# A change to a kernel

A Trainium2 kernel in raw Bass. Each change is traced through the code before it is run; then its result is given, and at the end why.

## The inputs

From the reference program:

~~~python
D_MODEL = 2048
BATCH = 1
SEQ = 256
DEPTH = 2
N_A_LAYERS = DEPTH // 2
N_B_LAYERS = DEPTH - N_A_LAYERS
CONV_WIDTH = 3
D_FF = ((8 * D_MODEL // 3 + 255) // 256) * 256
DIFF_HEADS = D_MODEL // 256
DIFF_HEAD_DIM = D_MODEL // DIFF_HEADS // 2
V_HEAD_DIM = 2 * DIFF_HEAD_DIM
QK_WIDTH = DIFF_HEADS * 2 * DIFF_HEAD_DIM
V_WIDTH = DIFF_HEADS * V_HEAD_DIM
ROT_DIM = DIFF_HEAD_DIM // 4
ROPE_THETA = 500000.0
Q_BLOCK = 128
DEEPNORM_ALPHA = (2.0 * DEPTH) ** 0.25
DEEPNORM_BETA = (8.0 * DEPTH) ** -0.25
LN_EPS = 1e-5
SUBLN_EPS = 1e-5
EPS = 1e-6
DSW_HEADS = 8
DSW_HEAD_DIM = D_MODEL // 16
DSW_WIDTH = DSW_HEADS * DSW_HEAD_DIM
DSW_PATTERNS = ((128, 1), (512, 4), (2048, 16))
DSW_BLOCK = 128
GLA_HEADS = 4
GLA_DK = D_MODEL // 16
GLA_DV = D_MODEL // 8
GLA_QK_WIDTH = GLA_HEADS * GLA_DK
GLA_WIDTH = GLA_HEADS * GLA_DV
GLA_RANK = 16
GLA_TAU = 16.0
S5_WIDTH = D_MODEL // 2
S5_GROUP = 16
S5_GROUPS = S5_WIDTH // S5_GROUP
S5_STATE = 64
S5_DT_MIN = 1e-3
CHUNK = 64
def setup_inputs(seed=0):
    out = dict(first_inputs(seed))
    for name, value in second_inputs(seed + 1).items():
        if name != "x":
            out[name + "_2"] = value
    return out
def setup_inputs(seed=0):
    import zlib
    import numpy as np
    out = dict(_drawn_inputs(seed))
    spreads = {}
    factors = {'b_subln_g': 3.703, 's5_b_glu_2': 3.266}
    for name, (base, spread) in spreads.items():
        noise = np.random.default_rng([zlib.crc32(name.encode()), seed]).standard_normal(out[name].shape)
        drawn = base * np.exp(spread * noise) if base else spread * noise
        out[name] = __import__('jax').numpy.asarray(drawn.astype(out[name].dtype))
    for name, factor in factors.items():
        out[name] = (out[name] * factor).astype(out[name].dtype)
    return out
~~~

## The kernel

This version passes the check below. Parts that the changes do not touch are left out, as marked.

~~~python
import math
from collections import deque
from contextlib import ExitStack
import numpy as np
import concourse.bass as bass
from concourse import mybir
F32 = mybir.dt.float32
BF16 = mybir.dt.bfloat16
I32 = mybir.dt.int32
ALU = mybir.AluOpType
ACT = mybir.ActivationFunctionType
AX = mybir.AxisListType
# ... lines 13 to 35 left out
CONST, NCONST = columns([("ident", 128), ("rope", 32), ("freq", 1), ("eps5", 1), ("eps6", 1), ("one", 1),
                         ("halfpi", 1), ("zero", 1), ("mask", 384), ("dmask", 384), ("dcount", 384),
                         ("lmask", 1024), ("time", 256)])
# ... lines 39 to 42 left out
def constants():
# ... lines 44 to 65 left out
    put("mask", np.concatenate([np.zeros((128, 128)), tri, tri], 1))
# ... lines 67 to 75 left out
    put("lmask", lm.reshape(128, 1024))
# ... lines 77 to 109 left out
    def add(name, w, col, width=512, rows=None):
# ... lines 111 to 161 left out
def two_block_model(nc, A, out):
    ctx = ExitStack()
    with ctx:
        def sb(name, shape, dt=F32):
            return ctx.enter_context(nc.sbuf_tensor(name, shape, dt))
        def sem(name):
            return ctx.enter_context(nc.semaphore(name))
# ... lines 169 to 184 left out
        PSG = [ctx.enter_context(nc.psum_tensor(f"PSG{i}", [128, 4, T], F32)) for i in range(2)]
        PB = ctx.enter_context(nc.psum_tensor("PB", [128, 4, 512], F32))
        d_in, d_pos, d_s5c, d_gw, d_cwst, d_csst, d_cwld = (
            sem(n) for n in ("d_in", "d_pos", "d_s5c", "d_gw", "d_cwst", "d_csst", "d_cwld"))
        d_x = [sem(f"d_x{g}") for g in range(4)]
        d_w = [sem(f"d_w{i}") for i in range(RF)]
        d_out = [sem(f"d_out{i}") for i in range(2)]
        d_bt = [sem(f"d_bt{i}") for i in range(2)]
        d_rot = [sem(f"d_rot{i}") for i in range(2)]
        s_hi, s_lo, s_mm = sem("s_hi"), sem("s_lo"), sem("s_mm")
        s_evac = [sem("s_evac0"), sem("s_evac1")]
        s_xh, s_xl = sem("s_xh"), sem("s_xl")
        a_own, v_own, g_own = sem("a_own"), sem("v_own"), sem("g_own")
        s_yh, s_yl = sem("s_yh"), sem("s_yl")
        s_conv, s_gs, s_hf, s_hh, s_hl = (sem(n) for n in ("s_conv", "s_gs", "s_hf", "s_hh", "s_hl"))
        s_sums, s_sumrd, s_cen, s_cmean, s_sq, s_tile, s_half = (
            sem(n) for n in ("s_sums", "s_sumrd", "s_cen", "s_cmean", "s_sq", "s_tile", "s_half"))
        s_msq, s_var, s_sqrt, s_nrm = (sem(n) for n in ("s_msq", "s_var", "s_sqrt", "s_nrm"))
        s_ang, s_trig, s_lamp, s_lams, s_lame = (sem(n) for n in ("s_ang", "s_trig", "s_lamp", "s_lams", "s_lame"))
        s_rot, s_rope, s_score, s_ss, s_max, s_exp, s_aa, s_tr, s_at = (
            sem(n) for n in ("s_rot", "s_rope", "s_score", "s_ss", "s_max", "s_exp", "s_aa", "s_tr", "s_at"))
        s_pv, s_of, s_norm, s_ln, s_rms, s_nout, s_nhi, s_nlo = (
# ... lines 207 to 215 stand in the diff
        s_gam, s_game, s_fg, s_kd, s_sg, s_glu = (
            sem(n) for n in ("s_gam", "s_game", "s_fg", "s_kd", "s_sg", "s_glu"))
        s_store = sem("s_store")
        groups, stage, chunks = weight_groups(A)
        def evac(gi):
            return s_evac[gi % 2], gi // 2 + 1
        def done(gi):
            return groups[gi]["first"] + len(groups[gi]["rows"])
        def cn(name, a=0, n=None):
            lo, hi = CONST[name]
            return CN[:, lo + a:hi if n is None else lo + a + n]
        def pr(name, a=0, n=1):
            lo = PARAM[name][0]
            return PR[:, lo + a:lo + a + n]
        def bc(ap, n):
            return ap.unsqueeze(1).broadcast_to([128, n, ap.shape[-1]])
        def bcl(ap, n):
            return ap.unsqueeze(2).broadcast_to([ap.shape[0], ap.shape[1], n])
# ... lines 234 to 253 left out
        def rowwise(ps):
            return ps[:, :, :].rearrange("p a b -> p (a b)").rearrange("p (t n) -> p t n", n=512)
# ... lines 256 to 303 left out
        GLA = dict(E=(scr(15360, 8, T), scr(11264, 8, T)), MS=scr(17408, 1024), RED=scr(18432, 384),
                   OF=scr(20736, 2, T), OQ=scr(21248, 2, T), SS=scr(18816, 2, 384), PP=scr(19584, 2, 384),
                   SM=scr(21760, 64), H=4, nv=2, ones=ONE_256, norm="gla_norm", q=QB, k=KB, b=BB, v=VB,
                   dst=YR[:, 8:16, :], base=0, norms=8, pv=8)
        XN0 = [GLA["E"][0][:, 0:4, :], GLA["E"][0][:, 4:8, :]]
# ... lines 309 to 311 left out
        R = 14336
        BT, CW = scr(R, 2, 2, 128), scr(R + 512, 1280)
# ... lines 314 to 319 left out
        HGRN = dict(E=(scr(R, 8, T), scr(R + 3968, 8, T)), MS=scr(R + 2048, 1024), RED=scr(R + 3072, 384),
                    OF=scr(R + 3456, 1, T), OQ=scr(R + 3712, 1, T), H=8, nv=1, ones=ONE_128, norm="hgrn_norm",
                    q=QH, k=KD1, b=BD, v=VI, dst=QH, base=4, norms=12, pv=20)
# ... lines 323 to 354 left out
        def gpsimd_program():
# ... lines 356 to 359 left out
            nc.gpsimd.memset(CX[:, :, 0:2], 0.0).then_inc(s_ones, 1)
            nc.gpsimd.wait_ge(s_xl, x_ready(3)[-1][1])
            for i, name in enumerate(("s5_cT_re", "s5_cT_im")):
                nc.gpsimd.dma_start(CT[i].rearrange("p a b -> p (a b)"), A[name]).then_inc(d_s5c, 16)
            t = own.mark(nc.gpsimd.memset(TCW, 0.0))
            nc.gpsimd.wait_ge(s_cp, 1)
            for j in range(8):
                if j:
                    nc.gpsimd.wait_ge(d_cwst, 16 * j)
                for r in range(2):
                    for e in range(2):
                        to = TCW[:, 640 * r:640 * r + 640].rearrange("p (q s) -> p q s", s=160)
                        nc.gpsimd.wait_ge(g_own, t)
                        t = own.mark(nc.gpsimd.tensor_copy(to[64 * e:64 * e + 64, :, 16 * e:16 * e + 16],
                                                           CP[r][64 * e:64 * e + 64, 4 * j:4 * j + 4, :]))
                nc.gpsimd.wait_ge(g_own, t)
                nc.gpsimd.dma_start(CWD[j], TCW).then_inc(d_cwst, 16)
            for n in range(16):
                nc.gpsimd.wait_ge(s_rot5, n + 1)
                nc.gpsimd.dma_start(CSD[n], TCS).then_inc(d_csst, 16)
            nc.gpsimd.wait_ge(s_xl, x_ready(4)[0][1])
            nc.gpsimd.dma_start(GW[0:16, :], A["gla_w_gate"]).then_inc(d_gw, 16)
# ... lines 382 to 387 stand in the diff
            nc.gpsimd.wait_ge(s_xl, x_ready(5)[-1][1])
            t = own.mark(nc.gpsimd.memset(ONES, 1.0))
            nc.gpsimd.wait_ge(g_own, t)
            nc.gpsimd.memset(ONES.rearrange("p (m w) -> p m w", w=128)[:, :, 0:1], 0.0).then_inc(s_ones, 1)
            def b_load(j):
                for r, name in enumerate(("s5_bT_re", "s5_bT_im")):
                    nc.gpsimd.dma_start(BT[:, j % 2, r, :], A[name][:, 128 * j:128 * j + 128]).then_inc(d_bt[j % 2], 16)
            def rotation_load(n):
                nc.gpsimd.dma_start(CS[n % 2].rearrange("p a b -> p (a b)"), CSD[n]).then_inc(d_rot[n % 2], 16)
            b_load(0)
            b_load(1)
            nc.gpsimd.dma_start(CW, CWD[0]).then_inc(d_cwld, 16)
            rotation_load(0)
            rotation_load(1)
            for n in range(16):
                if n % 2 == 0 and n // 2 + 2 < 8:
                    nc.gpsimd.wait_ge(s_bu, n + 2)
                    b_load(n // 2 + 2)
                if n < 14:
                    nc.gpsimd.wait_ge(s_xs, n + 1)
                    rotation_load(n + 2)
# ... lines 409 to 414 stand in the diff
            def mm(o, lhsT, rhs, start, stop):
                return nc.tensor.matmul(o, lhsT, rhs, start=start, stop=stop, skip_group_check=True)
            def free(*banks):
                for b in banks:
                    if b in bank_free:
                        nc.tensor.wait_ge(*bank_free[b])
            def gemm(gi, xh, xl, ready=None, row_major=False, rate=1, before=None, tail=None):
                g = groups[gi]
                ps = PSG[gi % 2]
                psr = rowwise(ps)
                if gi >= 2:
                    nc.tensor.wait_ge(*evac(gi - 2))
                seen = None
                for c, k0 in enumerate(g["rows"]):
                    i = g["first"] + c
                    rows = chunks[i][2]
                    h, l = (shaped(r, i % RB, rows, g["width"]) for r in (WH, WL))
                    if before:
                        before(c)
                    nc.tensor.wait_ge(s_lo, i + 1)
                    nk = rows // 128
                    if tail and c == len(g["rows"]) - 1:
                        for _ in range(rate):
                            side.step()
                        for m in range(4):
                            cs = slice(m * 128, m * 128 + 128)
                            for kk in range(nk):
                                k = k0 // 128 + kk
                                for n, (a, b) in enumerate(((h, xh), (h, xl), (l, xh))):
                                    last = mm(ps[:, m, :], a[:, kk, cs], b[k], False, kk == nk - 1 and n == 2)
                            if m == 3:
                                last.then_inc(s_mm, 1)
                            tail(m, last)
                        break
                    for kk in range(nk):
# ... lines 450 to 455 left out
                        if g["width"] == 16:
                            for n, (a, b) in enumerate(((h, xh), (h, xl), (l, xh))):
                                last = mm(ps[0:16, 0, :], a[:, kk, :], b[k], st and n == 0, sp and n == 2)
                        elif row_major:
                            for m in range(2):
                                cs = slice(m * 128, m * 128 + 128)
                                for n, (a, b) in enumerate(((xh, h), (xh, l), (xl, h))):
                                    last = mm(psr[:, m, :], a[k][:, cs], b[:, kk, :], st and n == 0, sp and n == 2)
                        else:
                            for m in range(4):
                                cs = slice(m * 128, m * 128 + 128)
                                for n, (a, b) in enumerate(((h, xh), (h, xl), (l, xh))):
                                    last = mm(ps[:, m, :], a[:, kk, cs], b[k], st and n == 0 and m % 2 == 0,
# ... lines 469 to 471 left out
                    last.then_inc(s_mm, 1)
                    for _ in range(max(1, rate - 1)):
                        side.step()
            def sum_features(n, bank, first, last):
                nc.tensor.wait_ge(s_sums, n + 1)
                mm(PB[:, bank, 0:T], ONE_D[:, :], SUMS[:, n % 2, :], first, last).then_inc(s_sumrd, 1)
            def sum_tiles(bank, src, first, last):
                for n in range(src.shape[1]):
                    t = mm(PB[:, bank, 0:T], ONE_D[:, :], src[:, n, :], first and n == 0,
                           last and n == src.shape[1] - 1)
                return t
            def layer_stats(L, g):
                if g == 0:
                    yield from idle(5)
                    sum_features(6 * L, 0, True, False)
                    yield
                if g == 1:
                    yield from idle(5)
                    sum_features(6 * L + 1, 0, False, True)
                    yield from idle(8)
                    sum_features(6 * L + 2, 1, True, False)
                    yield from idle(6)
                    sum_features(6 * L + 3, 1, False, False)
                    yield
                if g == 2:
                    yield from idle(3)
                    sum_features(6 * L + 4, 2, True, False)
                    yield from idle(5)
                    sum_features(6 * L + 5, 1, False, False)
                    yield
            def layer_residual(L, name, SQ, xh, xl, ready, rate, before=None):
                def tail(m, last):
                    if m == 1:
                        last.then_inc(s_half, 1)
# ... lines 506 to 521 left out
            def idle(n):
                for _ in range(n):
                    yield
# ... lines 525 to 539 left out
            nc.tensor.wait_ge(s_ones, 1)
# ... lines 541 to 543 left out
            def lambda_sums():
# ... lines 545 to 548 left out
                mm(PB[:, 3, 0:2], ONE_128[:, :], ASM[:, 36:38], True, True).then_inc(s_lams, 1)
# ... lines 550 to 558 left out
            bank_free[3] = (s_lame, 1)
            def rotate(r, dst, gi):
                nc.tensor.wait_ge(*evac(gi))
                free(0)
                for m in range(2):
                    t = mm(PB[0:32, m, :], CN[0:32, CONST["rope"][0]:CONST["rope"][1]],
                           dst[0:32, 2 * m:2 * m + 2, :], True, True)
                t.then_inc(s_rot, 1)
                bank_free[0] = (s_rope, r + 1)
                yield
                yield
            def scores(n, q, k, pair):
                free(0)
                for c, a in enumerate(pair):
                    mm(PB[:, c, 0:256], q[:, a, 128:256], k[:, a, :], True, True)
                    t = mm(PB[:, c, 256:384], q[:, a, 0:128], k[:, a, 0:128], False, True)
                t.then_inc(s_score, 1)
                bank_free[0] = (s_ss, n + 1)
                yield
                yield
            def turn(n, a, ready):
                nc.tensor.wait_ge(*ready)
                free(2)
                nc.tensor.transpose(PB[:, 2, 0:128], a[:, 256:384], cn("ident"))
                nc.tensor.transpose(PB[:, 2, 128:256], a[:, 0:128], cn("ident"))
                nc.tensor.transpose(PB[:, 2, 256:384], a[:, 128:256], cn("ident")).then_inc(s_tr, 1)
                bank_free[2] = (s_at, n + 1)
                yield
                yield
            def weighted(v, col, nv, at):
                free(3)
                for e in range(nv):
                    c = slice(col + 128 * e, col + 128 * e + 128)
                    mm(PB[:, 3, T * e:T * e + T], v[:, 0, c], at[:, 0:256], e == 0, False)
                    t = mm(PB[:, 3, T * e + 128:T * e + T], v[:, 1, c], at[:, 256:384], False, True)
                t.then_inc(s_pv, 1)
            def head_norm(n, nv, ones, OQ):
                bank_free[3] = (s_of, n + 1)
                yield
                nc.tensor.wait_ge(s_of, n + 1)
                free(2)
                for e in range(nv):
                    t = mm(PB[:, 2, 0:T], ones[:, :], OQ[:, e, :], e == 0, e == nv - 1)
                t.then_inc(s_norm, 1)
                bank_free[2] = (s_ln, n + 1)
# ... lines 604 to 630 left out
                    side.until(pairs[j - 2])
                side.add(rotate(2 * j, KA[j % 2], gk))
                gemm(gq, xh, xl, rate=3)
                pairs.append(side.add(heads(j, rotate(2 * j + 1, QA[j % 2], gq))))
            for j, gi in enumerate(stage["v"]):
                gemm(gi, xh, xl, row_major=True, rate=3)
                outs.append(side.add(outputs(j)))
            layer_residual(2, "b_out", SQB, columns_of(YH1), columns_of(YL1), [(s_nlo, k // 2 + 1) for k in range(NT)], 4,
                           lambda c: side.until(outs[c]))
            ffn(1)
            for g in range(4):
                nc.tensor.wait_ge(s_sq, 20 + g + 1)
                sum_tiles(1, SQF[g % 2], g == 0, g == 3).then_inc(s_tile, 1)
            def gla_heads(P):
                H, nv, base = P["H"], P["nv"], P["base"]
                q, k, E, RED = P["q"], P["k"], P["E"], P["RED"]
                def head(h):
                    n = base + h
                    kk, qq, e = k[:, h, :], q[:, h, :], E[h % 2]
# ... lines 650 to 661 stand in the diff
                            bank_free[2] = (s_xc, n + 1)
                        yield
                        yield
# ... lines 665 to 671 stand in the diff
                def finish(h):
                    yield from head_norm(P["norms"] + h, nv, P["ones"], P["OQ"])
                    yield
                for _ in range(5):
                    yield
                last = iter(())
                for h in range(H):
                    for _ in head(h):
                        next(last, None)
                        yield
                    for _ in last:
                        yield
                    last = finish(h)
                yield from last
            def gla_decay():
                nc.tensor.wait_ge(d_gw, 16)
                nc.tensor.wait_ge(*evac(stage["glow"][0]))
                for n in range(4):
                    t = mm(PB[:, n // 2, T * (n % 2):T * (n % 2) + T], GW[0:16, 128 * n:128 * n + 128], GL[0:16, :],
                           n % 2 == 0, True)
                t.then_inc(s_decp, 1)
                bank_free[0] = (s_gabs, 1)
# ... lines 694 to 696 left out
            def gla():
# ... lines 698 to 701 left out
                yield from gla_heads(GLA)
            def dilated():
                for gi in stage["ka"] + stage["qa"]:
                    nc.tensor.wait_ge(*evac(gi))
                for h in range(0, 8, 2):
                    yield from scores(8 + h // 2, QD0, KD0, (h, h + 1))
                    yield
                    for c in range(2):
                        yield
                        yield
                        yield from turn(8 + h + c, GLA["PP"][:, c, :], (s_aa, 8 + h // 2 + 1))
# ... lines 713 to 718 left out
                        bank_free[3] = (s_dil, h + c + 1)
# ... lines 720 to 751 left out
            def s5():
                nc.tensor.wait_ge(*evac(stage["u"][0]))
                nc.tensor.wait_ge(*evac(stage["u"][1]))
                def product(n):
                    j = n // 2
                    nc.tensor.wait_ge(d_bt[j % 2], 32 * (j // 2 + 1))
                    free(0)
                    for r in range(2):
                        for c in range(2):
                            q = (2 * n + c) % 4
                            rows = slice(32 * q, 32 * q + 32)
                            t = mm(PB[:, c, T * r:T * r + T], BT[rows, j % 2, r, :], U[rows, j, :], r == 0, True)
                    t.then_inc(s_bu, 1)
                    bank_free[0] = (s_br, n + 1)
                product(0)
                yield
                for n in range(16):
# ... lines 769 to 775 left out
                    nc.tensor.wait_ge(s_xs, n + 1)
                    nc.tensor.wait_ge(d_cwld, 16 * (j + 1))
                    free(2)
                    for c in range(2):
                        q = (i0 + c) % 4
                        for i, (r, z) in enumerate(((0, XS[:, 0, c, :]), (1, P2[:, 0, c, :]))):
                            last = mm(PB[:, 2, 0:T], CW[:, 640 * r + 128 * q:640 * r + 128 * q + 128], z,
                                      q == 0 and i == 0, q == 3 and i == 1)
                    last.then_inc(s_yb, 1)
                    if n % 2:
                        bank_free[2] = (s_ty, j + 1)
# ... lines 787 to 791 left out
            def hgrn():
# ... lines 793 to 797 left out
                yield from gla_heads(HGRN)
# ... lines 799 to 824 left out
        def scalar_program():
# ... lines 826 to 829 left out
            def hi(i):
# ... lines 831 to 834 left out
                act(shaped(WH, i % RB, rows, g["width"]), shaped(WF, i % RF, rows, g["width"]),
                    ACT.Copy).then_inc(s_hi, 1)
# ... lines 837 to 849 left out
            def keep(gi, dst, rate, func=ACT.Copy, scale=1.0, row_major=False):
                ps = gemm(gi, rate=rate)
                nc.scalar.wait_ge(s_mm, done(gi))
                act(dst, rowwise(ps) if row_major else ps[:, :, :], func, scale=scale).then_inc(s_evac[gi % 2], 1)
            def idle(n):
                for _ in range(n):
                    yield
            def layer_stats(L, g, SQ, gi):
                if g == 0:
                    yield
                if g == 1:
                    yield from idle(5)
                    nc.scalar.wait_ge(s_sumrd, 6 * L + 2)
                    act(STAT[:, 0, :], PB[:, 0, 0:T], ACT.Copy, scale=2.0).then_inc(s_cmean, 1)
# ... lines 864 to 866 left out
                    yield from idle(4)
# ... lines 868 to 870 left out
                if g == 2:
# ... lines 872 to 875 left out
                    act(ROOT[:, L:L + 1], cn("one"), ACT.Sqrt)
# ... lines 877 to 902 left out
            def layer_norm(L, SQ=None):
                m, s = STAT[:, 0, :], STAT[:, 1, :]
                nc.scalar.wait_ge(s_tile, 2 * L + 1)
                act(m, PB[:, 2, 0:T], ACT.Copy).then_inc(s_cmean, 1)
                act(s, PB[:, 2, 0:T], ACT.Square).then_inc(s_msq, 1)
                nc.scalar.wait_ge(s_var, L + 1)
                act(STAT[:, 2, :], STAT[:, 2, :], ACT.Sqrt, bias=cn("eps5")).then_inc(s_sqrt, 1)
                for p, (a, n) in enumerate(EAGER if SQ is None else GROUPS):
# ... lines 911 to 916 left out
                    if SQ is None:
                        act(XH[:, a:a + n, :], x, ACT.Copy).then_inc(s_xh, 1)
# ... lines 919 to 922 left out
            def rms_norm(k, XN):
                side.drain()
                nc.scalar.wait_ge(s_tile, 12 + k)
                act(STAT[:, 3, :], PB[:, 1, 0:T], ACT.Sqrt, bias=cn("eps6")).then_inc(s_sqrt, 1)
                if XN:
                    for p, (a, n) in enumerate(EAGER):
                        nc.scalar.wait_ge(s_nrm, 3 * PIECES + 4 + PIECES * k + p + 1)
                        act(XH[:, a:a + n, :], XN[p % 2][:, 0:n, :], ACT.Copy).then_inc(s_xh, 1)
            def head_norm(n, nv, eps, OF, OQ, pv, of_free):
                o = PB[:, 3, 0:nv * T].rearrange("p (a b) -> p a b", b=T)
                nc.scalar.wait_ge(s_pv, pv)
                if of_free:
                    nc.scalar.wait_ge(*of_free)
                act(OF[:, 0:nv, :], o, ACT.Copy)
                if n:
                    nc.scalar.wait_ge(s_norm, n)
                act(OQ[:, 0:nv, :], o, ACT.Square).then_inc(s_of, 1)
# ... lines 940 to 944 left out
                act(STAT[:, 3, :], PB[:, 2, 0:T], ACT.Ln, bias=cn(eps)).then_inc(s_ln, 1)
# ... lines 946 to 955 left out
            def gated(parts):
                for n, hi_ in parts:
                    nc.scalar.wait_ge(s_gy, n)
                    y, h = hi_
                    act(h, y, ACT.Copy).then_inc(s_gh, 1)
                    yield
            for g in range(4):
                nc.scalar.wait_ge(d_x[g], 16)
                act(four(XH, g), tiles(g), ACT.Copy).then_inc(s_xh, 1)
                if g < RF:
                    hi_to(g)
            for j in range(4):
                gb, gc, ga = stage["mix"][3 * j:3 * j + 3]
                ps = gemm(gb)
# ... lines 970 to 972 left out
                act(CB, ps[:, :, :], ACT.Copy).then_inc(s_evac[gb % 2], 1)
# ... lines 974 to 976 left out
                act(four(YH0, j), YF, ACT.Copy).then_inc(s_yh, 1)
# ... lines 978 to 980 left out
            def ffn(l):
                for j in range(11):
                    for part, dst, free_at in ((0, GA, s_gs), (1, UA, s_hf)):
                        gi = stage[f"up{l}"][2 * j + part]
                        ps = gemm(gi)
# ... lines 986 to 988 left out
                        for n in range(4):
                            f = NF * part + 4 * j + n
                            t = act(dst[:, n, :], ps[:, n, :], ACT.Identity, bias=pr("f_bias", 88 * l + f),
# ... lines 992 to 999 left out
                        else:
                            nc.scalar.wait_ge(s_hf, 11 * l + j + 1)
                            act(four(HH, j), HF, ACT.Copy).then_inc(s_hh, 1)
                layer_residual(1 + 2 * l, f"down{l}", SQF, 2)
                layer_norm(1 + 2 * l, SQF if l else None)
            def attention_tables():
# ... lines 1006 to 1011 left out
                act(COS, TRT[:, 2, :], ACT.Sin, bias=cn("halfpi"), scale=-1.0).then_inc(s_trig, 1)
# ... lines 1013 to 1015 left out
                act(ASM[:, 38:40], PB[:, 3, 0:2], ACT.Exp, scale=128.0).then_inc(s_lame, 1)
# ... lines 1017 to 1019 left out
            def diff_scores(h):
# ... lines 1021 to 1029 left out
                act(AT8[:, h, :], PB[:, 2, 0:384], ACT.Copy).then_inc(s_at, 1)
                yield
            def heads(j):
                yield from idle(3)
                yield from diff_scores(2 * j)
                yield from diff_scores(2 * j + 1)
            def outputs(j):
                for h in (2 * j, 2 * j + 1):
# ... lines 1038 to 1040 left out
                    act(YH1[:, 2 * h:2 * h + 2, :], ATT["OF"], ACT.Copy).then_inc(s_nhi, 1)
                    yield
            pairs, outs = [], []
            for j in range(4):
                gk, gq = stage["kq"][2 * j:2 * j + 2]
                ps = gemm(gk, rate=3)
# ... lines 1047 to 1050 left out
                act(KA[j % 2], ps[:, :, :], ACT.Copy).then_inc(s_evac[gk % 2], 1)
                side.add(idle(2))
# ... lines 1053 to 1059 left out
            def s5_tables():
# ... lines 1061 to 1070 left out
                act(cs, tmp2, ACT.Sin, bias=cn("halfpi"), scale=-1.0).then_inc(s_tab, 1)
                yield from idle(11)
                for n in range(16):
                    yield
                    yield
                    nc.scalar.wait_ge(s_ang5, n + 1)
                    if n:
                        nc.scalar.wait_ge(d_csst, 16 * n)
                    act(TSI, T2, ACT.Sin)
                    t = own.mark(act(T3, T2, ACT.Abs))
                    nc.scalar.wait_ge(a_own, t)
                    act(TCO, T3, ACT.Sin, bias=cn("halfpi"), scale=-1.0).then_inc(s_rot5, 1)
                    yield
                    yield
                    yield
            side.add(s5_tables())
            ffn(1)
            def gla_heads(P):
                H, nv, base, E, RED = P["H"], P["nv"], P["base"], P["E"], P["RED"]
                def exponentials(h):
                    n, e = base + h, E[h % 2]
                    if h >= 2:
                        nc.scalar.wait_ge(s_prod, 2 * n - 2)
                    t = own.mark(act(e[:, 7, 128:256], P["b"][:, h, 128:256], ACT.Copy))
# ... lines 1095 to 1100 stand in the diff
                    nc.scalar.wait_ge(s_cross, n + 1)
# ... lines 1102 to 1108 stand in the diff
                def finish(h):
                    n = P["norms"] + h
                    yield from head_norm(n, nv, "eps6", P["OF"], P["OQ"], P["pv"] + h + 1, (s_nout, n))
                    yield
                exponentials(0)
                yield
                exponentials(1)
                yield from idle(4)
                last = iter(())
                for h in range(H):
                    for _ in head(h):
                        next(last, None)
                        yield
                    for _ in last:
                        yield
                    last = finish(h)
                yield from last
            def gla_decay():
                yield
                nc.scalar.wait_ge(s_gabs, 1)
                act(BB, LG, ACT.Abs).then_inc(s_lg, 1)
                nc.scalar.wait_ge(s_lg, 1)
                t = own.mark(act(BB, BB, ACT.Exp, scale=-1.0))
                nc.scalar.wait_ge(a_own, t)
                act(BB, BB, ACT.Ln, bias=cn("one")).then_inc(s_lg, 1)
                yield
                yield
            def gla():
                nc.scalar.wait_ge(s_scan, 1)
                yield from gla_heads(GLA)
            def dilated():
                nc.scalar.wait_ge(s_nout, 12)
                nc.scalar.wait_ge(s_pv, 12)
                for h in range(0, 8, 2):
# ... lines 1143 to 1145 left out
                    exps(8 + h // 2, GLA["SS"], GLA["PP"], GLA["SM"])
                    yield
                    for c in range(2):
# ... lines 1149 to 1152 left out
                        nc.scalar.wait_ge(s_pv, 12 + h + c)
                        act(AT, PB[:, 2, 0:384], ACT.Copy).then_inc(s_at, 1)
# ... lines 1155 to 1159 left out
                        nc.scalar.wait_ge(s_pv, 12 + h + c + 1)
                        act(YR[:, h + c, :], PB[:, 3, 0:T], ACT.Copy).then_inc(s_dil, 1)
# ... lines 1162 to 1167 left out
            ps = gemm(gi, rate=3)
            nc.scalar.wait_ge(s_mm, done(gi))
            act(GL[0:16, :], ps[0:16, 0, :], ACT.Copy).then_inc(s_evac[gi % 2], 1)
# ... lines 1171 to 1183 left out
            nc.scalar.wait_ge(s_pv, 12)
# ... lines 1185 to 1197 left out
            def s5():
                yield
                for n in range(16):
                    if n:
                        nc.scalar.wait_ge(s_sscan, n)
                    for c in range(2):
                        t = own.mark(act(MG[:, c, :], cn("time"), ACT.Identity, scale=0.0,
                                         bias=MAG[:, 2 * n + c:2 * n + c + 1]))
                    nc.scalar.wait_ge(a_own, t)
                    act(MG[:, :, 0:1], MG[:, :, 0:1], ACT.Copy, scale=0.0).then_inc(s_mg, 1)
                    yield from idle(5 + n % 2)
                for g in range(2):
                    nc.scalar.wait_ge(s_ty, 8)
                    t = own.mark(act(four(U, g), four(U, g), ACT.Gelu_apprx_tanh))
                    nc.scalar.wait_ge(a_own, t)
                    act(four(UH, g), four(U, g), ACT.Copy).then_inc(s_uh, 1)
                    yield
                    yield
            def hgrn():
                while "idd" not in flags:
# ... lines 1218 to 1223 stand in the diff
            for j, gi in enumerate(stage["u"]):
                keep(gi, four(U, j), 3)
            s5_flow = side.add(s5())
            side.add(hgrn())
            for j, gi in enumerate(stage["fd"]):
                keep(gi, four(FF, j), 3, func=ACT.Sigmoid)
                nc.scalar.wait_ge(s_kd, j + 1)
                act(four(FF, j), four(FF, j), ACT.Ln).then_inc(s_fg, 1)
            for j, gi in enumerate(stage["qd"]):
                keep(gi, four(QH, j), 3, func=ACT.Silu)
            for j, gi in enumerate(stage["idd"]):
                keep(gi, VI[:, :, 512 * j:512 * j + 512], 3, row_major=True)
            flags.add("idd")
            gates = stage["cd_gate"]
            nc.scalar.wait_ge(s_scan, 2)
            for j, gi in zip(GATE_ORDER[0:3], gates[0:3]):
                keep(gi, four(GT1, j), 3, func=ACT.Silu)
            side.until(s5_flow)
            for j, gi in enumerate(stage["glu"]):
                ps = gemm(gi, rate=3)
                nc.scalar.wait_ge(s_mm, done(gi))
                for n in range(0, 4, 2):
                    if 2 * j + n // 2:
                        nc.scalar.wait_ge(s_glu, 2 * j + n // 2)
                    for m in range(2):
                        t = act(SG[:, m, :], ps[:, n + m, :], ACT.Sigmoid, bias=pr("b_glu", 4 * j + n + m))
# ... lines 1250 to 1264 left out
        def vector_program():
# ... lines 1266 to 1287 left out
            def add_tiles(n, src):
                if n >= 2:
                    nc.vector.wait_ge(s_sumrd, n - 1)
                nc.vector.tensor_reduce(SUMS[:, n % 2, :], src.rearrange("p n t -> p t n"), AX.X,
                                        ALU.add).then_inc(s_sums, 1)
            def idle(n):
                for _ in range(n):
                    yield
            ahead = {}
            def layer_stats(L, g, SQ, gi):
# ... lines 1298 to 1308 left out
                if g == 1:
                    yield from idle(4)
                    nc.vector.wait_ge(s_cmean, 2 * L + 1)
                    centre(0)
                    yield from idle(3)
# ... lines 1314 to 1318 left out
                    yield from idle(2)
# ... lines 1320 to 1323 left out
                if g == 2:
                    yield from idle(4)
                    add_squares(2)
                    yield
            def layer_residual(L, name, SQ, rate, before=None):
                for g, gi in enumerate(stage[name]):
                    x = tiles(g)
                    ps = gemm(gi, rate=rate, before=None if g else before)
                    if g < 2:
                        nc.vector.wait_ge(s_mm, done(gi))
                        stt(x, x, ALPHA, ps[:, :, :], ALU.mult, ALU.add).then_inc(s_evac[gi % 2], 1)
                    elif g == 2:
                        nc.vector.wait_ge(v_own, ahead[L, 2])
                        nc.vector.wait_ge(s_mm, done(gi))
                        tt(x, x, ps[:, :, :], ALU.add).then_inc(s_evac[gi % 2], 1)
                    else:
# ... lines 1340 to 1342 left out
                        tt(x[:, 0:2, :], x[:, 0:2, :], ps[:, 0:2, :], ALU.add).then_inc(s_cen, 1)
                        nc.vector.wait_ge(s_mm, done(gi))
                        tt(x[:, 2:4, :], x[:, 2:4, :], ps[:, 2:4, :], ALU.add).then_inc(s_evac[gi % 2], 1)
# ... lines 1346 to 1354 left out
            def residual(name, stats, rate=1, before=None):
                for g, gi in enumerate(stage[name]):
                    x = tiles(g)
                    ps = gemm(gi, rate=rate, before=before if g == 0 else None)
                    nc.vector.wait_ge(s_mm, done(gi))
                    tt(x, ps[:, :, :], x, ALU.add).then_inc(s_evac[gi % 2], 1)
# ... lines 1361 to 1365 left out
            def layer_norm(L, phase):
# ... lines 1367 to 1379 left out
                tt(s, PB[:, 1, 0:T], STAT[:, 1, :], ALU.subtract).then_inc(s_var, 1)
# ... lines 1381 to 1433 left out
            for j in range(4):
                gb, gc, ga = stage["mix"][3 * j:3 * j + 3]
                gemm(gb)
                ps = gemm(gc)
                nc.vector.wait_ge(s_mm, done(gc))
                nc.vector.wait_ge(*evac(gb))
                if j == 0:
                    nc.vector.wait_ge(s_ones, 1)
                    nc.vector.wait_ge(d_in, 32)
                tt(CX[:, :, 2:T + 2], ps[:, :, :], CB, ALU.mult).then_inc(s_evac[gc % 2], 1)
                ps = gemm(ga)
# ... lines 1445 to 1456 left out
                tt(YF, ps[:, :, :], CA, ALU.mult).then_inc(s_evac[ga % 2], 1)
# ... lines 1458 to 1461 left out
            def ffn(l):
                for j in range(11):
                    for part, dst in ((0, GA), (1, UA)):
                        gi = stage[f"up{l}"][2 * j + part]
                        ps = gemm(gi)
                        u = 22 * l + 2 * j + part
                        for tap, sh in ((1, 1), (0, 2)):
                            for n in range(4):
# ... lines 1470 to 1474 left out
                                ins = stt(dst[:, n, sh:T], ps[:, n, 0:T - sh], pr("f_conv", 264 * l + 88 * tap + f),
# ... lines 1476 to 1488 left out
            def attention_tables():
# ... lines 1490 to 1493 left out
                t = own.mark(ts(TRT[:, 0, :], TRT[:, 0, :], cn("freq"), None, ALU.mult))
# ... lines 1495 to 1511 left out
            def rotate(n, dst):
# ... lines 1513 to 1517 left out
                sw = PB[0:32, 0:2, :].rearrange("p a (b t) -> p (a b) t", t=T)
# ... lines 1519 to 1525 left out
            def scores(n, SS, SM, mask):
# ... lines 1527 to 1530 left out
                for c in range(2):
                    t = stt(SS[:, c, :], PB[:, c, 0:384], 128.0 ** -0.5, mask, ALU.mult, ALU.add)
                t.then_inc(s_ss, 1)
                nc.vector.wait_ge(s_ss, n + 1)
                nc.vector.tensor_reduce(SM[:, 0:2], SS[:, :, 0:256], AX.X, ALU.max, negate=True)
                nc.vector.tensor_reduce(SM[:, 2:4], SS[:, :, 256:384], AX.X, ALU.max, negate=True).then_inc(s_max, 1)
                yield
            def diff_scores(h):
                SM, PP = ASM, ATT["PP"]
                yield from scores(h, ATT["SS"], SM, cn("mask"))
# ... lines 1541 to 1556 left out
                yield from idle(4)
# ... lines 1558 to 1562 left out
            def outputs(j):
                for h in (2 * j, 2 * j + 1):
                    yield from idle(4)
# ... lines 1566 to 1587 left out
            def s5_tables():
# ... lines 1589 to 1615 left out
                yield
                x = T1.rearrange("p a b -> p (a b)").rearrange("p (a b) -> p a b", b=16)
                nc.vector.wait_ge(d_s5c, 32)
                tt(CP[0], CT[0], bcl(cr, 16), ALU.mult)
                after(tt(x, CT[1], bcl(ci, 16), ALU.mult))
                tt(CP[0], CP[0], x, ALU.subtract)
                after(tt(CP[1], CT[0], bcl(ci, 16), ALU.mult))
                after(tt(x, CT[1], bcl(cr, 16), ALU.mult))
                stt(CP[1], x, -1.0, CP[1], ALU.mult, ALU.subtract).then_inc(s_cp, 1)
                nc.vector.wait_ge(s_cp, 1)
                yield from idle(9)
                for n in range(16):
                    if n:
                        nc.vector.wait_ge(s_rot5, n)
                    for c in range(2):
                        t = ts(T1[:, c, :], cn("time"), th[:, 2 * n + c:2 * n + c + 1], None, ALU.mult)
                    after(t)
                    reduce_angle(T2, T1, T3).then_inc(s_ang5, 1)
                    yield from idle(5)
# ... lines 1635 to 1641 stand in the diff
                        nc.vector.wait_ge(s_prod, 2 * n - 2)
                    for l in range(1, 8):
                        width = 2 ** l
                        half = width // 2
                        src = bb.rearrange("p (n w) -> p n w", w=width)
                        to = e[:, l - 1, :].rearrange("p (n w) -> p n w", w=width)
                        mid = src[:, :, half - 1:half].broadcast_to([128, T // width, half])
                        tt(to[:, :, 0:half], mid, src[:, :, 0:half], ALU.subtract)
                        tt(to[:, :, half:width], src[:, :, half:width], mid, ALU.subtract)
                    ts(e[:, 7, 0:128], bb[:, 0:128], bb[:, 127:128], -1.0, ALU.subtract, ALU.mult).then_inc(s_dec, 1)
                def weigh(h):
                    nc.vector.wait_ge(s_dexp, base + h + 1)
                    for l in range(1, 9):
                        width = 2 ** l
                        for part, f in ((0, P["k"]), (1, P["q"])):
                            half = slice(part * width // 2, (part + 1) * width // 2)
                            e = E[h % 2][:, l - 1, :].rearrange("p (n w) -> p n w", w=width)[:, :, half]
                            f = f[:, h, :].rearrange("p (n w) -> p n w", w=width)[:, :, half]
                            t = tt(e, e, f, ALU.mult)
                    t.then_inc(s_wgh, 1)
                def head(h):
                    n = base + h
                    for m in range(2):
                        yield
# ... lines 1666 to 1677 stand in the diff
                    yield
                    if h + 2 < H:
                        decay(h + 2)
                    yield
                    yield
                    yield
                def finish(h):
                    yield from idle(3)
                    n = P["norms"] + h
                    nc.vector.wait_ge(s_rms, n + 1)
                    for e in range(nv):
                        t = stt(P["dst"][:, nv * h + e, :], P["OF"][:, e, :], pr(P["norm"], nv * h + e), STAT[:, 3, :],
                                ALU.mult, ALU.mult)
                    t.then_inc(s_nout, 1)
                    yield
                decay(0)
                yield
                decay(1)
                yield
                weigh(0)
                yield from idle(3)
                last = iter(())
                for h in range(H):
                    for _ in head(h):
                        next(last, None)
                        yield
                    for _ in last:
                        yield
                    last = finish(h)
                yield from last
            def scan(dst, ones, src, n):
                nc.vector.tensor_tensor_scan(dst.rearrange("p h t -> p (h t)"), ones,
                                             src.rearrange("p h t -> p (h t)"), 0.0, ALU.mult,
                                             ALU.add).then_inc(s_scan, 1)
                nc.vector.wait_ge(s_scan, n)
            def gla_decay():
                yield
                nc.vector.wait_ge(s_decp, 1)
                for n in range(4):
                    t = ts(LG[:, n, :], PB[:, n // 2, T * (n % 2):T * (n % 2) + T], pr("gla_b", n), None, ALU.add)
                t.then_inc(s_gabs, 1)
                nc.vector.wait_ge(s_lg, 1)
                nc.vector.wait_ge(s_gabs, 1)
                t = own.mark(ts(LG, LG, 0.0, 1.0 / 16, ALU.min, ALU.mult))
                nc.vector.wait_ge(s_lg, 2)
# ... lines 1723 to 1725 left out
                nc.vector.wait_ge(s_ones, 2)
                nc.vector.wait_ge(v_own, t)
                scan(BB, GLA["MS"], LG, 1)
                yield
            def gla():
                nc.vector.wait_ge(*evac(stage["kb"][0]))
                nc.vector.wait_ge(*evac(stage["qb"][0]))
                yield from gla_heads(GLA)
            def dilated():
                SS, PP, SM = GLA["SS"], GLA["PP"], GLA["SM"]
                for h in range(0, 8, 2):
                    n = 8 + h // 2
                    yield from scores(n, SS, SM, cn("dmask"))
                    nc.vector.wait_ge(s_exp, n + 1)
                    t = own.mark(tt(PP, PP, bc(cn("dcount"), 2), ALU.mult))
                    nc.vector.wait_ge(v_own, t)
                    nc.vector.tensor_reduce(SM[:, 8:10], PP[:, :, 0:256], AX.X, ALU.add)
                    t = own.mark(nc.vector.tensor_reduce(SM[:, 10:12], PP[:, :, 256:384], AX.X, ALU.add))
# ... lines 1744 to 1752 left out
                    for c in range(2):
                        yield from idle(5)
                        while "va" not in flags:
                            yield
                        yield from idle(2)
# ... lines 1758 to 1799 left out
            def s5():
# ... lines 1801 to 1804 left out
                for n in range(16):
                    j = n // 2
                    co, si = CS[n % 2][:, 0:2, :], CS[n % 2][:, 2:4, :]
                    bu = PB[:, 0:2, :].rearrange("p c (r t) -> p r c t", t=T)
# ... lines 1809 to 1833 left out
                    tt(P2[:, 0, :, :], P2[:, 0, :, :], XS[:, 1, :, :], ALU.add).then_inc(s_xs, 1)
                    yield
                    yield
                    if n % 2:
                        yield
                        nc.vector.wait_ge(s_yb, n + 1)
                        stt(U[:, j, :], U[:, j, :], pr("s5_d", j), PB[:, 2, 0:T], ALU.mult, ALU.add).then_inc(s_ty, 1)
# ... lines 1841 to 1846 left out
            def hgrn():
# ... lines 1848 to 1851 left out
                nc.vector.wait_ge(s_xs, 16)
                nc.vector.wait_ge(s_ul, 2)
                yield from gla_heads(HGRN)
# ... lines 1855 to 1887 left out
            nc.vector.wait_ge(s_ones, 3)
# ... lines 1889 to 1977 left out
~~~

## The check

Each version is built for the chip and then run in the instruction-level simulator with its race detector on. The run must end, and the outputs must be finite and agree with the reference within bounds. A version can fail by a data race, a semaphore race, a deadlock, NaN or inf, wrong values, a read of memory that it has not written, or a refusal by the build. The simulator fills memory that was never written with NaN and refuses most reads of bytes that still belong to an earlier tile.

## Change 1, to the kernel above

~~~diff
--- before.py
+++ after.py
@@ -207,9 +207,9 @@
             sem(n) for n in ("s_pv", "s_of", "s_norm", "s_ln", "s_rms", "s_nout", "s_nhi", "s_nlo"))
         s_tab, s_tabv, s_cp, s_ang5, s_rot5 = (
             sem(n) for n in ("s_tab", "s_tabv", "s_cp", "s_ang5", "s_rot5"))
-        s_decp, s_gabs, s_lg, s_ones, s_scan, s_dec, s_dexp, s_wgh, s_prod, s_ms, s_cross, s_xc, s_red = (
+        s_decp, s_gabs, s_lg, s_ones, s_scan, s_dec, s_dexp, s_wgh, s_prod, s_ms, s_cross, s_xc, s_red, s_lev, s_dg = (
             sem(n) for n in ("s_decp", "s_gabs", "s_lg", "s_ones", "s_scan", "s_dec", "s_dexp", "s_wgh", "s_prod",
-                             "s_ms", "s_cross", "s_xc", "s_red"))
+                             "s_ms", "s_cross", "s_xc", "s_red", "s_lev", "s_dg"))
         s_dil, s_gy, s_gh, s_gl = (sem(n) for n in ("s_dil", "s_gy", "s_gh", "s_gl"))
         s_bu, s_br, s_mg, s_sscan, s_xs, s_yb, s_ty, s_uh, s_ul = (
             sem(n) for n in ("s_bu", "s_br", "s_mg", "s_sscan", "s_xs", "s_yb", "s_ty", "s_uh", "s_ul"))
@@ -382,6 +382,7 @@
             nc.gpsimd.wait_ge(s_xl, x_ready(4)[-1][1])
             nc.gpsimd.wait_ge(d_csst, 16 * 16)
             nc.gpsimd.wait_ge(d_cwst, 16 * 8)
+            nc.gpsimd.memset(GLA["RED"], 0.0)
             t = own.mark(nc.gpsimd.memset(GLA["MS"], 1.0))
             nc.gpsimd.wait_ge(g_own, t)
             nc.gpsimd.memset(GLA["MS"].rearrange("p (m w) -> p m w", w=128)[:, :, 0:1], 0.0).then_inc(s_ones, 1)
@@ -409,6 +410,8 @@
                 if n % 2 and n < 15:
                     nc.gpsimd.wait_ge(s_yb, n + 1)
                     nc.gpsimd.dma_start(CW, CWD[n // 2 + 1]).then_inc(d_cwld, 16)
+            nc.gpsimd.wait_ge(s_xs, 16)
+            nc.gpsimd.memset(HGRN["RED"], 0.0).then_inc(s_ones, 1)
         def tensor_program():
             side = Side()
             bank_free = {}
@@ -650,12 +653,16 @@
                     for m in range(2):
                         c = slice(128 * m, 128 * m + 128)
                         nc.tensor.wait_ge(s_wgh, n + 1)
-                        free(0)
-                        for l in range(8):
+                        free(0, 1)
+                        for l in range(6):
                             lhs, rhs = (kk[:, c], qq[:, c]) if l == 0 else (e[:, l - 1, c], e[:, l - 1, c])
-                            last = mm(PB[:, l // 4, 128 * (l % 4):128 * (l % 4) + 128], lhs, rhs, l % 4 == 0, True)
+                            mm(PB[:, l // 4, 128 * (l % 4):128 * (l % 4) + 128], lhs, rhs, l % 4 == 0, True)
+                        for l, a, w in ((6, 0, 64), (5, 0, 32), (5, 64, 32)):
+                            o, i = 256 + a + w, 128 * m + a
+                            last = mm(PB[a:a + w, 1, o:o + w], e[:, l, i:i + w], e[:, l, i + w:i + 2 * w], False, True)
                         last.then_inc(s_prod, 1)
                         bank_free[0] = (s_ms, 2 * n + m + 1)
+                        bank_free[1] = (s_lev, 2 * n + m + 1)
                         if m == 0:
                             free(2)
                             mm(PB[:, 2, 0:128], e[:, 7, 0:128], e[:, 7, 128:256], True, True).then_inc(s_cross, 1)
@@ -665,7 +672,7 @@
                     yield
                     yield
                     nc.tensor.wait_ge(s_xc, n + 1)
-                    nc.tensor.wait_ge(s_red, 2 * n + 2)
+                    nc.tensor.wait_ge(s_dg, 2 * n + 2)
                     weighted(P["v"], 128 * nv * h, nv, RED)
                     yield
                     yield
@@ -1095,6 +1102,17 @@
                     nc.scalar.wait_ge(a_own, t)
                     nc.scalar.wait_ge(s_dec, n + 1)
                     act(e, e, ACT.Exp).then_inc(s_dexp, 1)
+                def levels(n, m):
+                    nc.scalar.wait_ge(s_ms, 2 * n + m + 1)
+                    for a, w in ((0, 64), (0, 32), (64, 32)):
+                        o, i = 256 + a + w, 256 * m + a + w
+                        t = act(RED[a:a + w, i:i + w], PB[a:a + w, 1, o:o + w], ACT.Copy)
+                    t.then_inc(s_lev, 1)
+                def diagonal(n, m):
+                    nc.scalar.wait_ge(s_red, 2 * n + m + 1)
+                    for b in range(0, 128, 32):
+                        t = act(RED[b:b + 32, 256 * m + b:256 * m + b + 32], P["MS"][b:b + 32, 192:224], ACT.Copy)
+                    t.then_inc(s_dg, 1)
                 def head(h):
                     n = base + h
                     yield
@@ -1102,7 +1120,16 @@
                     if h:
                         nc.scalar.wait_ge(s_pv, P["pv"] + h)
                     act(RED[:, 128:256], PB[:, 2, 0:128], ACT.Copy).then_inc(s_xc, 1)
-                    yield from idle(6)
+                    levels(n, 0)
+                    yield
+                    diagonal(n, 0)
+                    yield
+                    levels(n, 1)
+                    yield
+                    diagonal(n, 1)
+                    yield
+                    yield
+                    yield
                     if h + 2 < H:
                         exponentials(h + 2)
                     yield
@@ -1218,6 +1245,7 @@
                     yield
                 nc.scalar.wait_ge(s_scan, 2)
                 nc.scalar.wait_ge(s_ul, 2)
+                nc.scalar.wait_ge(s_ones, 4)
                 yield from gla_heads(HGRN)
             nc.scalar.wait_ge(s_gam, 1)
             act(SM1[:, 0:16], SM1[:, 0:16], ACT.Exp).then_inc(s_game, 1)
@@ -1635,7 +1663,7 @@
             side.add(s5_tables())
             ffn(1)
             def gla_heads(P):
-                H, nv, base, E, RED, MS = P["H"], P["nv"], P["base"], P["E"], P["RED"], P["MS"]
+                H, nv, base, E, MS = P["H"], P["nv"], P["base"], P["E"], P["MS"]
                 def decay(h):
                     n, bb, e = base + h, P["b"][:, h, :], E[h % 2]
                     if h >= 2:
@@ -1666,12 +1694,18 @@
                         nc.vector.wait_ge(s_prod, 2 * n + m + 1)
                         if 2 * n + m:
                             nc.vector.wait_ge(s_red, 2 * n + m)
-                        tt(MS, PB[:, 0:2, :].rearrange("p a b -> p (a b)"), cn("lmask"), ALU.mult).then_inc(s_ms, 1)
+                        ps = PB[:, 0:2, :].rearrange("p a b -> p (a b)").rearrange("p (l t) -> p l t", t=128)
+                        mask = cn("lmask").rearrange("p (l t) -> p l t", t=128)
+                        some = MS[:, 0:192].rearrange("p (l t) -> p l t", t=32)
+                        for b in range(0, 128, 32):
+                            t = tt(some[b:b + 32, :, :], ps[b:b + 32, 0:6, b:b + 32], mask[b:b + 32, 0:6, b:b + 32],
+                                   ALU.mult)
+                        t.then_inc(s_ms, 1)
                         nc.vector.wait_ge(s_ms, 2 * n + m + 1)
-                        if h:
-                            nc.vector.wait_ge(s_pv, P["pv"] + h)
-                        nc.vector.tensor_reduce(RED[:, 256 * m:256 * m + 128], MS.rearrange("p (l t) -> p t l", l=8),
-                                                AX.X, ALU.add).then_inc(s_red, 1)
+                        if 2 * n + m:
+                            nc.vector.wait_ge(s_dg, 2 * n + m)
+                        nc.vector.tensor_reduce(MS[:, 192:224], some.rearrange("p l t -> p t l"), AX.X,
+                                                ALU.add).then_inc(s_red, 1)
                         yield
                     if h + 1 < H:
                         weigh(h + 1)
~~~

### Trace

1. Hunks in order.
- Two semaphores are added: `s_lev`, `s_dg`.
- GpSimd: `memset(GLA["RED"], 0.0)` before the `MS` memset, with no increment. At the end, `wait_ge(s_xs, 16)` and a memset of `HGRN["RED"]` that increments `s_ones` (to 4).
- TensorE `head`: six full 128x128 products (was eight), then three small ones into bank 1 columns 256:384; `free(0, 1)`; `bank_free[1] = (s_lev, ...)`; `weighted` waits on `s_dg`, not `s_red`.
- ScalarE: `levels` (bank 1 to `RED`), `diagonal` (`MS[.., 192:224]` to `RED`); `idle(6)` is replaced; `hgrn` waits `s_ones` 4.
- VectorE: four 32-partition masked products into `MS[:, 0:192]`, and a reduce into `MS[:, 192:224]`. The `s_pv` wait goes; an `s_dg` wait comes.

2. Is the arithmetic complete? Decay stores width `2**l` in `e[:, l-1]`. Old products 1 to 5 use `e[:,0..4]`, widths 2 to 32, so they lie inside 32x32 diagonal blocks; product 0 is the k·q diagonal. Old products 6 and 7 used `e[:,5]` (width 64) and `e[:,6]` (width 128). The new triples are:
- `(6,0,64)`: o=320, k columns i:i+64, q columns i+64:i+128, output `PB[0:64,1,320:384]`.
- `(5,0,32)`: o=288, `PB[0:32,1,288:320]`.
- `(5,64,32)`: o=352, i=128m+64, `PB[64:96,1,352:384]`.

`levels` has a=0,w=64: `RED[0:64, 256m+64:256m+128]`; a=0,w=32: `RED[0:32, 256m+32:+64]`; a=64,w=32: `RED[64:96, 256m+96:+128]`. With four diagonal blocks this covers every s<=t cell once. A scale hidden in `lmask` would now be missed on two levels, but its contents are partly unprinted; the cross block already goes to `RED` by a plain `Copy`, so a scale there would have been inconsistent. The mask slice `[b:b+32, 0:6, b:b+32]` has the old flat layout.

3. Do the small products accumulate onto old sums? `l == 4` has start=True and writes all four quadrants of bank 1, so its zero region clears the whole bank's bits. `l == 5` sets columns 128:256. The triples use start=False. `(6,0,64)` sets quadrants 0,1 at 320:384; `(5,0,32)` finds 288:320 clear; `(5,64,32)` is in quadrant 2, where 352:384 is still clear. The Trainium skill's PSUM page says bits go by quadrant and column and a clear bit means overwrite. This closes, for m=0 and m=1 alike. Output starts 0 and 64 with M=64 and 32 are quadrant positions.

4. Bank 1 now has two readers. VectorE reads products 4,5 and increments `s_ms`; ScalarE's `levels` waits `s_ms` 2n+m+1, so the two reads do not collide. TensorE's next write waits both `s_ms` and `s_lev`. For n=0: m=0 gives `bank_free[1]=(s_lev,1)`, m=1 gives 2; GLA's last head n=3 gives 8.
Suspicion: `scores` in `dilated` writes banks 0 and 1 but calls only `free(0)`, which waits `s_ms`. Could it overwrite bank 1 under `levels(3,1)`? TensorE has first issued `weighted` after `wait_ge(s_dg, 2 * n + 2)`, that is 8, and `diagonal(3,1)` follows `levels(3,1)` on ScalarE, a strict FIFO. Closed by that wait. HGRN's last head is covered likewise; its first `free(1)` finds `s_lev` 8 already met.

5. `MS` and `RED` hazards. VectorE's products at trip 2n+m wait `s_red` 2n+m, so the earlier reduce has read `MS[:,0:192]`. The reduce waits `s_ms` for its input and `s_dg` 2n+m before overwriting 192:224, which `diagonal` reads after `s_red` 2n+m+1. Counts: one increment per (n,m) of each; HGRN base=4 starts at 9, after GLA's 8.
The dropped `s_pv` wait guarded `RED` against the previous head's `weighted`. VectorE no longer writes `RED`; ScalarE does, and its `wait_ge(s_pv, P["pv"] + h)` precedes the cross copy, `levels` and `diagonal`. The wait moved with the writer.

6. Does a cycle arise? Heads start after five yields on each engine. Per head, by yield count: TensorE does m=0 at 0, m=1 at 2, `weighted` at 6. VectorE does m=0 at 1, m=1 at 3, `weigh` at 4, `decay` at 5. ScalarE does copy and `levels(n,0)` at 1, `diagonal` at 2, `levels` at 3, `diagonal` at 4, `exponentials` at 7 (six yields, as `idle(6)` gave).
Waits: ScalarE 1 on VectorE 1, on TensorE 0; TensorE 2 on ScalarE 1; VectorE 3 on TensorE 2 and ScalarE 2; ScalarE 3 on VectorE 3; TensorE 6 on ScalarE 4. VectorE 1 of the next head needs ScalarE 4 of this one. None points to a later count. Same-count waits of ScalarE on VectorE depend on how the main `gemm` loops place their steps; those lines are left out.

7. Operands. VectorE products have one PSUM and one SBUF input, both starting at b in {0,32,64,96}; no pair of SBUF inputs. ScalarE copies take starts 0,32,64,96, and PSUM reads are allowed. GpSimd touches SBUF only. `P["MS"]` exists in both dictionaries, and ScalarE unpacks `RED`.

8. The zeros of `GLA["RED"]` (18432:18816). The memset has no increment of its own; is it ordered before `weighted` reads? The `MS` memset follows it, is waited through `g_own`, and then `s_ones` reaches 2. A core serves Pool instructions in order and completion needs all eight cores, so the later completion covers the first. Then VectorE waits `s_ones` 2, scans, and ScalarE waits `s_scan` 1. `MS` occupies 17408:18432 and `SS` begins at 18816, so the named neighbours do not touch it. Whether an unprinted buffer such as `LG` uses those columns in between cannot be read here.

9. The zeros of `HGRN["RED"]` (R+3072 = 17408:17792). `MS` ends at 17408 and `OF` starts at 17792, so nothing in HGRN's dictionary overwrites them. ScalarE waits `s_ones` 4 before its first `RED` write, and TensorE reads after `s_dg`. VectorE's waits for 3 still mean the third memset, since only GpSimd increments.
Could the memset hit a live S5 buffer? After `s_xs` 16, TensorE still reads `XS[:,0]` and `P2[:,0]` for n=15, whereas VectorE's reads of `CS` for n=15 are done (`rotation_load` treats `s_xs` n+1 as freeing `CS`). `BT` and `CW` end at 16128. The S5 placements are left out; if these columns hold `CS`, the wait is the right one; if `XS` or `P2`, it would race. Nothing printed places `XS` or `P2` there.

10. Does the `s_ones` 4 wait block? It needs `s_xs` 16 from VectorE's `s5`; ScalarE waits `s_ul` 2 just before, and VectorE waits `s_xs` 16 then `s_ul` 2. GpSimd's last `s_yb` wait is at n=13 (value 14), and its wait does not depend on HGRN. No cycle.

11. Weighing: no printed line gives a failure. The riskiest access is the late memset of `HGRN["RED"]`, which rests on `wait_ge(s_xs, 16)` and an unprinted layout; the next is bank 1 under `scores`, closed by `wait_ge(s_dg, 2 * n + 2)`. The forecast is a pass, with a data race in the late memset as the main remaining risk.

Verdict before the run: it passes the check (chance of passing: 77 in 100).

### Result

The version passed the check. It also gave the right result on a Trainium2 chip.

## Why change 1 passed

A near version failed with a data race:

~~~text
PsumBankConflict: PSUM bank conflict (core 0): Activation READ(PB) and the earlier DVE READ(PB) both use PSUM bank 5, partitions 0-31, and nothing orders them: the earlier instruction is DVE instruction #1380 and engine Activation is only synchronized with DVE instructions through #1377.
Prior Instruction I-33738 : DVE TensorTensor wait:S[s_prod]>=1 out=[dt.float32@SCR_set+17408:[[22848, 32], [1, 192]]] in=[dt.float32@PB_set:[[2048, 32], [128, 6], [1, 32]], dt.float32@CN_set+1318:[[2598, 32], [128, 6], [1, 32]]] op=AluOpType.mult 
[cut]
~~~

From that version to this one:

~~~diff
--- before.py
+++ after.py
@@ -1104,5 +1104,5 @@
                     act(e, e, ACT.Exp).then_inc(s_dexp, 1)
                 def levels(n, m):
-                    nc.scalar.wait_ge(s_prod, 2 * n + m + 1)
+                    nc.scalar.wait_ge(s_ms, 2 * n + m + 1)
                     for a, w in ((0, 64), (0, 32), (64, 32)):
                         o, i = 256 + a + w, 256 * m + a + w
~~~

ScalarE's new `levels` reads `PB[a:a + w, 1, o:o + w]` while VectorE reads the same bank: `ps[b:b + 32, 0:6, b:b + 32]` takes products 4 and 5 from bank 1. The columns differ, but the bank and the quadrants are shared. `nc.scalar.wait_ge(s_ms, 2 * n + m + 1)` orders the two, because `s_ms` rises only on the last of VectorE's four products.

The near version waited on `s_prod` there. That orders both readers after TensorE, and neither after the other. The message names the pair: Activation READ(PB) and DVE READ(PB) in PSUM bank 5, partitions 0-31. The DVE instruction is #1380, a TensorTensor with `s_prod`>=1 and a [1, 192] output: the b = 0 product of the first trip. PB's bank 1 is bank 5 if PB follows the four banks of `PSG`.

The rule comes from the message and from the Trainium skill's PSUM page: two engines on one bank and quadrant collide, reads against reads included. The write side holds too: TensorE's next trip calls `free(0, 1)`, which waits on both `s_ms` and `s_lev`.

The trace in hindsight. The forecast was right. Step 4 decided it: it named the two readers of bank 1 and closed them by "`levels` waits `s_ms` 2n+m+1", the one line in which the near version differs. 

Step 11 ranked the memset of `HGRN["RED"]` as riskier than bank 1, and the near run failed in bank 1. Steps 2, 6, 8 and 9 left doubts resting on unprinted lines: the contents of `lmask`, the `gemm` stepping, what uses 18432:18816, and the S5 layout at 17408:17792. The simulator pass settles them for the checker. The chip gave the right result too, which supports the arithmetic of step 2 but proves no ordering.

To carry over. When a change gives a second engine a read of a PSUM bank and quadrant that another engine already reads, check that one reader waits on the other's completion; a shared wait on the matmul is not enough, even for disjoint columns.
